# A change to a kernel

A Trainium2 kernel in raw Bass. Each change is traced through the code before it is run; then its result is given, and at the end why.

## The inputs

From the reference program:

~~~python
D_MODEL = 1024
BATCH = 1
SEQ = 256
DEPTH = 4
N_MIXERS = 3
GRID_W = 64
D_FF = 2816
NORM_EPS = 1e-6
HG_HEADS = 8
HG_DK = D_MODEL // HG_HEADS
HG_DV = D_MODEL // HG_HEADS
HG_CHUNK = 16
NA_HEADS = 16
NA_HEAD_DIM = D_MODEL // NA_HEADS
NA_WIN_R = 8
NA_WIN_C = 16
MLA_HEADS = 16
MLA_Q_LORA = 768
MLA_KV_LORA = 256
MLA_NOPE = 64
MLA_ROPE = 32
MLA_V = 64
ROPE_THETA = 10000.0
Q_BLOCK = 128
N_A = (DEPTH + 2) // 3
N_B = (DEPTH + 1) // 3
N_C = DEPTH // 3
NEG_INF = -1e30
DEPTH_2 = 2
HEAD_DIM = 64
CONV_CH = 256
CONV_K = 31
SC_CH = 256
SC_K = 3
SWA_Q_HEADS = 4
SWA_KV_HEADS = 2
WINDOW = 128
BLOCK = 128
FOX_HEADS = 4
N_BUCKETS = 32
MAX_DISTANCE = 128
N_BRANCH = 4
EPS = 1e-6
NEG_INF_2 = -1e30
SWA_COLS = (SWA_Q_HEADS + 2 * SWA_KV_HEADS) * HEAD_DIM
FOX_COLS = 3 * FOX_HEADS * HEAD_DIM + FOX_HEADS
SPLITS = tuple(int(s) for s in np.cumsum(_SIZES)[:-1])
IN_COLS = int(sum(_SIZES))
_drawn_inputs = setup_inputs
def setup_inputs(seed=0):
    out = dict(first_inputs(seed))
    for name, value in second_inputs(seed + 1).items():
        if name != "x":
            out[name + "_2"] = value
    return out
def setup_inputs(seed=0):
    import zlib
    import numpy as np
    out = dict(_drawn_inputs(seed))
    spreads = {}
    factors = {'na_q_norm': 8.0,
     'na_k_norm': 8.0,
     'mla_q_a_norm': 8.0,
     'mla_kv_a_norm': 8.0,
     'mla_q_norm': 8.0,
     'mla_k_norm': 8.0,
     'conf_dw_b_2': 4.549,
     'conf_ln_g_2': 45.752,
     'conf_ln_b_2': 113.125,
     'swa_q_norm_2': 50.442,
     'swa_k_norm_2': 56.626,
     'swa_sink_2': 200.0,
     'fox_q_norm_2': 54.164,
     'fox_k_norm_2': 58.955,
     'ffn2_norm_2': 12.257,
     'rel_bias_2': 49.096,
     'ffn1_norm_2': 8.0,
     'b_forget_2': 28.056,
     'mix_norm_2': 2.68}
    for name, (base, spread) in spreads.items():
        noise = np.random.default_rng([zlib.crc32(name.encode()), seed]).standard_normal(out[name].shape)
        drawn = base * np.exp(spread * noise) if base else spread * noise
        out[name] = __import__('jax').numpy.asarray(drawn.astype(out[name].dtype))
    for name, factor in factors.items():
        out[name] = (out[name] * factor).astype(out[name].dtype)
    return out
~~~

## The kernel

This version passes the check below. Parts that the changes do not touch are left out, as marked.

~~~python
from contextlib import ExitStack
import numpy as np
import concourse.bass as bass
from concourse import mybir
F32 = mybir.dt.float32
F32R = mybir.dt.float32r
BF16 = mybir.dt.bfloat16
U8 = mybir.dt.uint8
ACT = mybir.ActivationFunctionType
ALU = mybir.AluOpType
AX_X = mybir.AxisListType.X
P = 128
T = 256
TT = T // P
# ... lines 15 to 21 left out
LOW = 3
TURN = 6
SPARE = 2
TILES = 16
SLAB = TILES * P
NEG = -1e30
HG_HEADS = 8
# ... lines 29 to 36 stand in the diff
NA_HEADS = 16
NA_DIM = 64
GRID_W = 64
NA_WIN_C = 16
NA_RPB = (15, 31)
MLA_HEADS = 16
MLA_Q = 768
# ... lines 44 to 57 left out
def plan():
    at, out = 0, []
    for kind in MIXERS:
# ... lines 61 to 64 left out
        out.append((ffn1, mix, ffn2))
    return out, at
STAGES, SLABS = plan()
def gate_sigmoids():
    done, out = 0, []
    for kind in MIXERS:
        done += FI
        if kind == "hg":
            out.append(done + HG_HEADS)
# ... lines 74 to 77 left out
PARAMS = {}
def _params():
    at = 0
    for name, width in (
        [(f"norm{l}_{s}", KC) for l in range(LAYERS_1 + LAYERS_2) for s in range(3)]
# ... lines 83 to 93 left out
CONSTS = {}
# ... lines 95 to 108 left out
    def up(self, sem, n=1):
        self[sem] = self.get(sem, 0) + n
        return self[sem]
    def now(self, sem):
        return self.get(sem, 0)
def build(nc, W, PRM, CST, START, RPB, XIN, OUT, TOE_ROWS, TOE):
    ctx = ExitStack()
    with ctx:
        def sb(name, shape, dt=F32):
            return ctx.enter_context(nc.sbuf_tensor(name, shape, dt))
        def sem(name):
            return ctx.enter_context(nc.semaphore(name))
# ... lines 121 to 148 left out
        work = sb("work", [P, 10 * KC * T])
        acc = [ctx.enter_context(nc.psum_tensor(f"acc{i}", [P, 2, T], F32)) for i in range(4)]
        wide = ctx.enter_context(nc.psum_tensor("wide", [P, 4, 2, T], F32))
        prod, stat = [wide[:, 0], wide[:, 2]], [wide[:, 1], wide[:, 3]]
# ... lines 153 to 183 left out
        evac = sem("evac")
# ... lines 185 to 187 left out
        sq_taken = sem("sq_taken")
        root_ready = sem("root_ready")
        spread_done = sem("spread_done")
        sum_ready = sem("sum_ready")
        stat_done = sem("stat_done")
        var_ready = sem("var_ready")
        guess_ready = sem("guess_ready")
        rstd_ready = sem("rstd_ready")
        norm_ready = sem("norm_ready")
        gate_ready = sem("gate_ready")
        tree_ready = sem("tree_ready")
        keys_ready = sem("keys_ready")
        tree_done = sem("tree_done")
        tree_taken = sem("tree_taken")
        forget_ready = sem("forget_ready")
        copied = sem("copied")
        mix_taken = sem("mix_taken")
        mix_ready = sem("mix_ready")
# ... lines 206 to 215 left out
        ot_high = sem("ot_high")
# ... lines 217 to 221 left out
        def par(name, i=0, n=1, p=P):
            a, _ = PARAMS[name]
# ... lines 224 to 247 left out
        def half64(h):
            return slice(64 * (h % 2), 64 * (h % 2) + 64)
        def part32(h):
            return slice(32 * (h % 4), 32 * (h % 4) + 32)
# ... lines 252 to 256 left out
        hg_v = region(9).rearrange("p (a n) -> p a n", a=TT)
        hg_sg = [hg_f[b // 2][:, 2 * (b % 2):2 * (b % 2) + 2, :] for b in range(4)]
        hg_km = act3(0)
        hg_o, hg_sq = act3(0), act3(3)
# ... lines 261 to 297 left out
        def _(sp):
# ... lines 299 to 343 left out
        def _(pe):
            c = Counts()
            n_prod = [0]
# ... lines 347 to 358 left out
            def bank():
                n = n_prod[0]
                n_prod[0] += 1
                if n >= 2:
                    pe.wait_ge(evac, n - 1)
                return prod[n % 2]
# ... lines 365 to 400 left out
            def project(s, rhs=operand, **kw):
                slab_in(s)
                chunks(bank(), s, rhs, **kw).then_inc(slab_done, 1)
            def opening(s, low_early):
                b = bank()
# ... lines 406 to 420 left out
                b = bank()
# ... lines 422 to 431 left out
            def project_tokens(s, n_slabs, cols, k_per_slab):
                out = [bank() for _ in range(TT)]
                k = 0
                for j in range(n_slabs):
                    slab_in(s + j)
                    ks = list(range(k, min(k + k_per_slab, KC)))
                    for i, kk in enumerate(ks):
                        for tt in range(TT):
                            tok = slice(tt * P, (tt + 1) * P)
# ... lines 441 to 445 left out
            def value_part(out, s, part):
                slab_in(s)
                for i in range(4):
                    k = 4 * part + i
                    for tt, tok in enumerate(slice(t * P, (t + 1) * P) for t in range(TT)):
# ... lines 451 to 454 left out
            def ffn(s0, low_early):
                def gate(out, s):
                    for n in range(2):
                        for k in range(KC):
                            wh, wl = tile_of(s, n * KC + k)
                            nc.tensor.matmul(out[:, n, :, :], wh, xs[:, :, k, :], start=(k == 0), stop=False, skip_group_check=True)
                            last = nc.tensor.matmul(out[:, n, 0, :], wl, xh[:, k, :], start=False, stop=(k == KC - 1), skip_group_check=True)
                    return last
                def down(s, f, opens=False, final=False):
                    for n in range(KC):
                        for k in range(2):
                            last = three(acc[n // 2][:, n % 2, :], tile_of(s, 2 * n + k),
# ... lines 467 to 471 left out
                base, hids = n_prod[0], c.now(hid_ready)
                assert base % 2 == 0
                opening(s0, low_early)
                if s0 == 0:
                    pe.wait_ge(start_loaded, 16)
                    nc.tensor.matmul(acc[0][0:SWA_HEADS, :, :].rearrange("p a t -> p (a t)"), par("relb", 0, SWA_HEADS, BUCKETS),
                                     start_const[0:BUCKETS, HOT:HOT + 2 * T], start=True, stop=True).then_inc(toe_row, 1)
                first = s0 + 2
                for u in range(2):
# ... lines 481 to 483 left out
                    gate(gates, s).then_inc(slab_done, 1)
                    slab_in(s + 1)
                    pe.wait_ge(evac, base + 2 * u + 2)
                    gate(ups, s + 1).then_inc(slab_done, 1)
# ... lines 488 to 492 left out
                with pe.Fori(1, (FI - 1) // 2) as i:
                    for u in range(2):
# ... lines 495 to 497 left out
                        gate(gates, s).then_inc(slab_done, 1)
                        pe.wait_ge(low_ready, i * TURN + (s + 2))
                        pe.wait_ge(evac, i * 4 + (base + 2 * u + 2))
                        gate(ups, s + 1).then_inc(slab_done, 1)
# ... lines 502 to 504 left out
                n_prod[0] += 2 * (FI - 1)
# ... lines 506 to 511 left out
            def attention(kind, heads, scores, values):
                probs, probsT = buffers[kind]
                pairs = heads // 2
                exps = c.now(exp_done)
                c.up(exp_done, heads)
                def step(i, between=None):
                    if i == 2:
                        pe.wait_ge(evac, n_prod[0])
                    if i < pairs:
# ... lines 521 to 523 left out
                        for tt in range(TT):
                            for n in range(terms):
                                for u in range(2):
                                    lhs, rhs = scores(2 * i + u, tt)[n]
                                    last = nc.tensor.matmul(acc[2 * (i % 2) + u][:, tt, :], lhs, rhs, start=(n == 0),
# ... lines 529 to 531 left out
                    if i >= 3:
# ... lines 533 to 536 left out
                        for kt in range(TT):
                            for u in range(2):
                                last = nc.tensor.matmul(stat[pair % 2][half64(u), 0, :], values(2 * pair + u, kt), probsT[u][:, kt, :],
# ... lines 540 to 543 left out
                    if 2 <= i < pairs + 2:
                        for u in range(2):
                            pe.wait_ge(p_ready, c.up(p_ready))
                            for kt in range(TT):
                                for tt in range(TT):
                                    last = nc.tensor.transpose(prod[u][:, kt, tt * P:(tt + 1) * P],
# ... lines 550 to 552 left out
            def hg(s):
# ... lines 554 to 557 left out
                def sums(name):
                    n = TREE_STEP[name]
                    if n >= 2:
                        kind, g = TREE_STEPS[n - 2]
# ... lines 562 to 567 left out
                    return acc[2 * (n % 2):2 * (n % 2) + 2]
                def heads_of(g):
                    return [(h, h - g * GROUP) for h in range(g * GROUP, (g + 1) * GROUP)]
                def toks():
                    return [slice(tt * P, (tt + 1) * P) for tt in range(TT)]
                def own_tokens(g):
                    pe.wait_ge(tree_ready, b_grown + GROWN["own", g])
                    out = sums(("own", g))
                    for h, i in heads_of(g):
                        for tok in toks():
                            last = nc.tensor.matmul(out[i // 2][:, i % 2, tok], hg_ks[:, h, tok], hg_q[:, h, tok], start=True, stop=True)
                    last.then_inc(tree_done, 1)
                def level(n, g):
                    half = HALVES[n]
                    if n:
                        pe.wait_ge(keys_ready, c.up(keys_ready))
                    out = sums((n, g))
                    for h, i in heads_of(g):
                        for tok in toks():
                            o = out[i // 2][:, i % 2, tok]
                            if n:
                                last = nc.tensor.matmul(o, hg_km[:, h, tok], sides(hg_qy[:, h, tok], half), start=True, stop=True)
                                continue
                            o4 = o.rearrange("p (b two l) -> p b two l", two=2, l=half)
                            for keys, queries, side in ((hg_kg, hg_qf, 1), (hg_kx, hg_qy, 0)):
                                q4 = queries[:, h, tok].rearrange("p (b two l) -> p b two l", two=2, l=half)
                                last = nc.tensor.matmul(o4[:, :, side, :], keys[:, h, tok], q4[:, :, side, :],
                                                        start=True, stop=True, skip_group_check=True)
                    last.then_inc(tree_done, 1)
                def across(g):
                    lo, hi = toks()
                    pe.wait_ge(tree_ready, b_grown + GROWN[6, g])
                    out = sums(("across", g))
                    for h, i in heads_of(g):
                        nc.tensor.matmul(out[i // 2][:, i % 2, hi], hg_kg[:, h, lo], hg_qf[:, h, hi], start=True, stop=True)
                        last = nc.tensor.matmul(out[i // 2][:, i % 2, lo], hg_kx[:, h, hi], hg_qy[:, h, lo], start=True, stop=True)
                    last.then_inc(tree_done, 1)
                def outputs(g):
                    out = sums(("out", g))
                    for h, i in heads_of(g):
                        for tt, tok in enumerate(toks()):
                            o = out[i // 2][:, i % 2, tok]
                            nc.tensor.matmul(o, hg_v[:, tt, h * P:(h + 1) * P], hg_ad[:, h, tok], start=True, stop=False)
                            last = nc.tensor.matmul(o, hg_v[:, 1 - tt, h * P:(h + 1) * P], hg_ao[:, h, tok], start=False, stop=True)
                    last.then_inc(tree_done, 1)
                def output_sums(g):
                    b = stat_bank()
                    for j in range(2):
                        pe.wait_ge(sq_ready, c.up(sq_ready))
                        for i in range(2):
                            at = 2 * j + i
                            last = nc.tensor.matmul(b[0:32, 0, :], con("whole", 6 - 2 * at, 32), hg_sq[:, GROUP * g + at, :],
                                                    start=(at == 0), stop=(at == 3))
                    last.then_inc(stat_done, 1)
                    return (n_stat[0] - 1) % 2
                def out_product(s, part, u):
                    if u == 0:
                        slab_in(s)
# ... lines 626 to 644 stand in the diff
                for n in range(1, 6):
                    project(s + 6 + n)
                    level(n, 0)
# ... lines 648 to 684 stand in the diff
                c.up(mix_taken, 2)
                out_product_by_chunks(s + 22, 1)
                for u in range(2):
                    out_product(s + 23, 1, u)
            def head_sums(kind, j, b):
                pe.wait_ge(sq_ready, c.up(sq_ready))
# ... lines 691 to 695 left out
            def spread(q, chunks_out):
                for chunk, out in chunks_out:
                    g, at = chunk // 4, chunk % 4
                    a, _ = CONSTS["spread"]
                    rows = slice(32 * g, 32 * g + 8)
                    last = nc.tensor.matmul(out, cst[rows, a + at * P:a + (at + 1) * P], guess[rows, q, 0:T], start=True, stop=True)
                last.then_inc(spread_done, 1)
            def spread_heads(q):
                pe.wait_ge(root_ready, c.up(root_ready))
                for j in range(4):
                    spread(q, [(2 * j + i, acc[j][:, i, :]) for i in range(2)])
            def na(s):
                opening(s, False)
                normed = c.now(norm_ready)
# ... lines 710 to 723 left out
                out = [bank() for _ in range(TT)]
# ... lines 725 to 727 left out
                pe.wait_ge(norm_ready, normed + 4)
# ... lines 729 to 732 left out
                out = [bank() for _ in range(TT)]
                value_part(out, s + 10, 0)
                pe.wait_ge(norm_ready, c.up(norm_ready, 8))
# ... lines 736 to 742 left out
            def spread_ropes(q, g, chunks_out):
                for at, out in chunks_out:
                    a, _ = CONSTS["spread"]
                    rows = slice(32 * g, 32 * g + 8)
                    last = nc.tensor.matmul(out, cst[rows, a + 2 * P * at:a + 2 * P * (at + 1):2], guess[rows, q, 0:T], start=True, stop=True)
                last.then_inc(spread_done, 1)
            def mla(s):
                mixes, norms = c.now(mix_ready), c.now(norm_ready)
                c.up(mix_ready, 9 + 2)
                c.up(norm_ready, 1 + 4 + 2 + 2)
                def up(s):
                    project(s, mixed, k_chunks=6)
                def keys_and_values(s):
                    slab_in(s)
                    for u in range(2):
                        chunks(bank(), s, lambda k: mixed(6 + k), k_chunks=2, first=8 * u).then_inc(mid_done, 1)
                        b = bank()
                        for tt in range(TT):
                            tok = slice(tt * P, (tt + 1) * P)
# ... lines 762 to 764 left out
                def rotate(mixed_by_now, sources):
                    pe.wait_ge(mix_ready, mixes + mixed_by_now)
                    b = bank()
# ... lines 768 to 798 left out
                pe.wait_ge(norm_ready, norms + 1)
# ... lines 800 to 810 left out
                q0, b = n_stat[0] % 2, stat_bank()
# ... lines 812 to 814 left out
                for j in range(4):
                    spread(qk, [(2 * j + i, acc[j][:, i, :]) for i in range(2)])
                up(s + 9)
                query_sums(0, b, 1)
                for g in range(2):
                    pe.wait_ge(norm_ready, norms + 1 + g + 1)
                    spread_ropes(qk, g, [(i, acc[g][:, i, :]) for i in range(2)])
# ... lines 822 to 824 left out
                q1, b = n_stat[0] % 2, stat_bank()
# ... lines 826 to 828 left out
                ropes = bank()
                roped = n_prod[0]
                spread_ropes(q0, 0, [(i, ropes[:, i, :]) for i in range(2)])
                for j in range(2):
                    spread(q0, [(2 * j + i, acc[2 + j][:, i, :]) for i in range(2)])
                up(s + 12)
                query_sums(1, b, 1)
                pe.wait_ge(norm_ready, norms + 1 + 4 + 2 + 2)
# ... lines 837 to 841 left out
                def second_half():
                    pe.wait_ge(root_ready, c.up(root_ready))
                    b = bank()
                    spread_ropes(q1, 0, [(i, b[:, i, :]) for i in range(2)])
                    for j in range(2):
                        b = bank()
                        spread(q1, [(2 * j + i, b[:, i, :]) for i in range(2)])
                    pe.wait_ge(evac, n_prod[0])
# ... lines 850 to 859 left out
            def branches(s):
# ... lines 861 to 872 left out
                normed, copies = c.now(norm_ready), c.now(pt_ready)
                c.up(norm_ready, 5)
                pe.wait_ge(var_ready, n_stat[0])
                def scores(i, norms):
                    pe.wait_ge(norm_ready, normed + norms)
# ... lines 878 to 880 left out
                    for tt in range(TT):
                        for n in range(terms):
                            for u in range(2):
                                lhs, rhs = br_scores(2 * i + u, tt)[n]
                                last = nc.tensor.matmul(acc[2 * (i % 2) + u][:, tt, :], lhs, rhs, start=(n == 0), stop=(n == terms - 1))
                                if tt == TT - 1 and n == terms - 1:
                                    last.then_inc(s_done, 1)
                def turn(i):
                    for u in range(2):
                        pe.wait_ge(p_ready, c.up(p_ready))
                        for kt in range(TT):
                            for tt in range(TT):
                                last = nc.tensor.transpose(acc[2 * (i % 2) + u][:, kt, tt * P:(tt + 1) * P],
# ... lines 894 to 904 left out
                def branch(s, br):
                    slab_in(s)
                    for j in range(4):
                        last = chunks(bank(), s, lambda k: mixed(2 * br + k), k_chunks=2, first=4 * j)
# ... lines 909 to 955 left out
            def br_scores(h, tt):
                tok = slice(tt * P, (tt + 1) * P)
# ... lines 958 to 976 left out
        def _(act):
# ... lines 978 to 999 left out
            def ahead(s, n=1):
                for j in range(s + HIGH, s + n + HIGH):
                    if j < SLABS + SPARE:
                        split(j)
# ... lines 1004 to 1010 left out
            def complete(gain, signal, s=None, slabs=(0, 1, 2, 3)):
                for j in range(4):
                    act.wait_ge(signal, c.up(signal))
                    for k in (2 * j, 2 * j + 1):
                        high_part(k, gain).then_inc(xh_ready, 1)
                    pair = slice(2 * j, 2 * j + 2)
# ... lines 1017 to 1059 left out
            def attention(heads, kind, sign=1.0):
                probs, probsT = buffers[kind]
                tables("natural_log_exp_and_others")
                pairs = heads // 2
                def step(i):
                    for u in range(2):
                        h = 2 * i + u
                        if 2 <= i < pairs + 2:
                            act.wait_ge(t_done, c.up(t_done))
                            nc.scalar.activation(probsT[u], prod[u][:, :, :], ACT.Copy).then_inc(pt_ready, 1)
                        if i < pairs:
                            act.wait_ge(logits_ready, c.up(logits_ready))
                            st = small[:, h % 4, :]
                            for tt in range(TT):
                                last = nc.scalar.activation(probs[h % 4][:, tt, :], acc[h % 4][:, tt, :], ACT.Exp, bias=st[:, tt:tt + 1], scale=sign,
# ... lines 1075 to 1080 left out
            def hg(s, which, gain):
# ... lines 1082 to 1094 left out
                def keys(n, g):
                    act.wait_ge(tree_ready, b_grown + GROWN[n - 1, g])
                    part = slice(g * GROUP, (g + 1) * GROUP)
                    out = hg_km[:, part, :].rearrange("p c (b two l) -> p (c b) two l", two=2, l=HALVES[n])
                    src = sides(hg_kg[:, part, :].rearrange("p c t -> p (c t)"), HALVES[n])
                    nc.scalar.activation(out, src, ACT.Copy).then_inc(keys_ready, 1)
                def copy(name, out):
                    n = TREE_STEP[name]
                    act.wait_ge(tree_done, b_done + n + 1)
                    for i in range(2):
                        b = 2 * name[1] + i
                        last = nc.scalar.activation(out[:, 2 * b:2 * b + 2, :], acc[2 * (n % 2) + i][:, :, :], ACT.Copy)
                    last.then_inc(copied, 1)
                def output_squares(g):
                    n = TREE_STEP["out", g]
                    act.wait_ge(tree_done, b_done + n + 1)
                    for i in range(2):
# ... lines 1112 to 1120 stand in the diff
                    ahead(s + j)
                    forget(j // 2, j % 2)
                for j in range(4, 6):
                    ahead(s + j)
                    c.up(evac)
                ahead(s + 6)
                forget(0, 2)
                copy(("own", 0), hg_ad)
                for n in range(1, 6):
                    keys(n, 0)
                    ahead(s + 6 + n)
                    if n <= 3:
                        forget((n + 0) // 2, 2 + n % 2)
                    else:
                        c.up(evac)
                skip_stat()
# ... lines 1137 to 1168 stand in the diff
                c.up(tree_ready, len(GROWN))
                c.up(tree_done, len(TREE_STEPS))
                complete(gain, evac, s + 20, (None, 2, None, 3))
            def head_square(kind, j, src, taken=None):
                if taken is not None:
                    act.wait_ge(sq_taken, taken)
                act.wait_ge(evac, c.up(evac))
                square(squares_at[kind][j % 2], src)
            def na(s, gain):
                root(T)
                base = c.now(sq_taken)
                taken = {2: base + 1, 3: base + 2, 4: base + 3, 6: base + 4, 7: base + 5}
                for j in range(8):
                    ahead(s + j)
                    head_square("na", j, (na_q if j < 4 else na_k)[:, 2 * (j % 4):2 * (j % 4) + 2, :], taken.get(j))
# ... lines 1184 to 1254 left out
            def branches(s, gain, l):
# ... lines 1256 to 1279 left out
                def exponents(i):
                    tables("natural_log_exp_and_others")
                    for h in (2 * i, 2 * i + 1):
                        act.wait_ge(logits_ready, c.up(logits_ready))
                        st = small[:, h % 4, :]
                        for tt in range(TT):
                            last = nc.scalar.activation(probs[h % 4][:, tt, :], acc[2 * (i % 2) + h % 2][:, tt, :], ACT.Exp, bias=st[:, tt:tt + 1],
# ... lines 1287 to 1291 left out
                def turned(i):
                    for u in range(2):
                        act.wait_ge(t_done, c.up(t_done))
                        nc.scalar.activation(probsT[u], acc[2 * (i % 2) + u][:, :, :], ACT.Copy).then_inc(pt_ready, 1)
# ... lines 1296 to 1298 left out
                def gate(g):
                    at = 8 * (0, 1, 2, 0)[g // 4] + 2 * (g % 4)
                    sigmoid(br_g[:, at:at + 2, :], (gs, hid)[(g + g // 13) % 2][:, :, :])
# ... lines 1302 to 1310 left out
                gate(0)
                gate(1)
# ... lines 1313 to 1317 left out
                gate(2)
                gate(3)
# ... lines 1320 to 1325 left out
                gate(4)
                ahead(s + 18)
                gate(5)
                output_high(3)
                for g in range(6, 12):
                    ahead(s + 13 + g)
                    gate(g)
# ... lines 1333 to 1338 left out
                gate(12)
                root(T)
                ahead(s + 28)
                gate(13)
# ... lines 1343 to 1346 left out
                gate(14)
                ahead(s + 30)
                gate(15)
                c.up(evac, 4)
                for j in range(4):
                    pair = slice(2 * j, 2 * j + 2)
# ... lines 1353 to 1387 left out
        def _(dve):
            c = Counts()
            n_prod = [0]
# ... lines 1391 to 1395 left out
            def own(ins, signal):
                ins.then_inc(signal, 1)
                dve.wait_ge(signal, c.up(signal))
            def product(s=None):
                n = n_prod[0]
                n_prod[0] += 1
# ... lines 1402 to 1405 left out
                return prod[n % 2]
# ... lines 1407 to 1410 left out
            def lows(s, n=1):
                for j in range(s + LOW, s + n + LOW):
                    if j < SLABS + SPARE:
                        dve.wait_ge(slab_done, j + 1 - LOW)
                        low_of(j)
            def half_low(s, part, signal):
# ... lines 1417 to 1419 left out
                v.tensor_tensor(low[:, s % LOW, cols], raw[:, s % RAW, cols], high[:, s % HIGH, cols].bitcast(F32),
                                ALU.subtract).then_inc(signal, 1)
# ... lines 1422 to 1441 left out
            def split(src, at, n, signal, out=None):
                h, rest = out or (xh, xl)
                link(v.tensor_copy(h[:, at:at + n, :], src))
                own(v.tensor_tensor(rest[:, at:at + n, :], src, h[:, at:at + n, :].bitcast(F32), ALU.subtract), signal)
# ... lines 1446 to 1465 left out
            def scaled(out, bank, factor=None):
                if factor is None:
                    own(v.tensor_tensor(out, bank, over(rstd[:, :], 2), ALU.mult), evac)
                else:
                    own(v.scalar_tensor_tensor(out, bank, factor, over(rstd[:, :], 2), ALU.mult, ALU.mult), evac)
            def columns(q=None):
# ... lines 1472 to 1475 left out
                own(v.tensor_copy(rstdT[:, :], stat[q][:, 0, 0:TT]), var_ready)
            def values(s, out, cols, at=0):
                for tt in range(TT):
                    b = product(s)
                    own(v.tensor_scalar(out[:, tt, at:at + cols], b[:, :, :].rearrange("p a t -> p (a t)")[:, 0:cols],
                                        rstdT[:, tt:tt + 1], None, ALU.mult), evac)
# ... lines 1482 to 1497 left out
            def ffn(s0, gain, low_early, between=None):
# ... lines 1499 to 1513 left out
                if s0 == 0:
                    dve.wait_ge(toe_row, 1)
                    v.tensor_copy(toe_rows, acc[0][0:SWA_HEADS, :, :].rearrange("p a t -> p (a t)")).then_inc(toe_rows_done, 1)
                lows(s0)
                dve.wait_ge(vec_step, c.up(vec_step))
                own(v.tensor_tensor(hid[:, :, :], product(s0 + 1)[:, :, :], sg[:, :, :], ALU.mult), evac)
# ... lines 1520 to 1552 left out
                n_prod[0] += 2 * (FI - 1)
                if between:
                    between()
                for j in range(4):
# ... lines 1557 to 1561 left out
                    ins = v.scalar_tensor_tensor(pair, acc[j][:, :, :], 0.5, pair, ALU.mult, ALU.add)
# ... lines 1563 to 1572 left out
            def attention(heads, kind, bias=None):
                probs, _ = buffers[kind]
                pairs = heads // 2
                def largest(h):
                    st, b = small[:, h % 4, :], acc[h % 4][:, :, :]
# ... lines 1578 to 1593 left out
                def step(i):
                    for u in range(2):
                        if i < pairs:
                            largest(2 * i + u)
                        if 1 <= i <= pairs:
# ... lines 1599 to 1605 left out
            def head_norms(outs):
                for j, (out, gain) in enumerate(outs):
                    dve.wait_ge(spread_done, c.up(spread_done))
                    v.scalar_tensor_tensor(out, out, par(gain), acc[j][:, :, :], ALU.mult, ALU.mult).then_inc(norm_ready, 1)
                    c.up(norm_ready)
            def hg(s, which, gain):
# ... lines 1612 to 1620 left out
                def decayed(b):
                    dve.wait_ge(forget_ready, b_forget + 4 * (b // 2) + 3 + b % 2)
                    pair = slice(2 * b, 2 * b + 2)
# ... lines 1624 to 1633 left out
                def grow(n, g):
                    half = HALVES[n]
                    nb = half_size // (2 * half)
                    if n == 0:
                        total[g] = [of_group(f, g) for f in hg_f]
                    pairs = pairs_of[g] = [t[:, 0:2 * nb].rearrange("p (b two) -> p b two", two=2) for t in total[g]]
                    dve.wait_ge(tree_done, b_done + TREE_STEP[n, g] + 1)
                    dve.wait_ge(vec_step, c.now(vec_step))
                    for a, side, t in ((hg_qf, 1, pairs[0]), (hg_qy, 0, pairs[1]), (hg_kg, 0, pairs[0]), (hg_kx, 1, pairs[1])):
                        blocks = of_group(a, g).rearrange("p (b two l) -> p b two l", two=2, l=half)[:, :, side, :]
                        factor = t[:, :, 1 - side].unsqueeze(2).to_broadcast([P, nb, half])
                        last = v.tensor_tensor(blocks, blocks, factor, ALU.mult)
                    last.then_inc(tree_ready, 1)
                    c.up(tree_ready)
                def taken(n, g):
                    half = HALVES[n]
                    nb = half_size // (2 * half)
                    pairs = pairs_of[g]
                    if half < HALVES[-1]:
                        if n % 2 == 0:
                            spare = of_group(hg_ks, g)
                            new = [spare[:, d * half_size // 2:d * half_size // 2 + nb] for d in range(2)]
                        else:
                            new = [of_group(f, g)[:, 0:nb] for f in hg_f]
                        for d in range(2):
                            last = v.tensor_tensor(new[d], pairs[d][:, :, 0], pairs[d][:, :, 1], ALU.mult)
                        last.then_inc(vec_step, 1)
                        c.up(vec_step)
                        total[g] = new
                    if n == 0:
                        dve.wait_ge(copied, b_copied + COPIES["own", g])
                    dve.wait_ge(tree_taken, c.now(tree_taken))
                    mask = levels[:, n, :].unsqueeze(1).to_broadcast([P, GROUP, P])
                    for i in range(2):
                        b = 2 * g + i
                        last = v.copy_predicated(halves(hg_ad[:, 2 * b:2 * b + 2, :]), mask, halves(acc[2 * (TREE_STEP[n, g] % 2) + i][:, :, :]))
                    last.then_inc(tree_taken, 1)
                    c.up(tree_taken)
                def gate(j):
                    if j > 16:
                        dve.wait_ge(gate_ready, c.up(gate_ready))
                    scaled(gs[:, :, :], product(s + j)[:, :, :])
                    c.up(sig_ready)
                def gated_outputs(g):
                    n = TREE_STEP["out", g]
                    dve.wait_ge(vec_step, c.now(vec_step))
                    for i in range(2):
                        b = 2 * g + i
                        dve.wait_ge(sq_ready, c.up(sq_ready))
                        last = v.scalar_tensor_tensor(hg_o[:, 2 * b:2 * b + 2, :], acc[2 * (n % 2) + i][:, :, :],
                                                      par(f"hg_g{HG_LAYERS[which]}"), hg_sg[b], ALU.mult, ALU.mult)
                    own(last, mix_taken)
# ... lines 1686 to 1697 stand in the diff
                        v.tensor_tensor(ol[:, pair, :], hg_o[:, pair, :], oh[:, pair, :].bitcast(F32), ALU.subtract).then_inc(mix_ready, 2)
                        c.up(mix_ready, 2)
                def part_sum(j):
                    b = product(None if j % 2 == 0 else s + 20 + j // 2)
                    pair = x[:, 2 * j:2 * j + 2, :]
                    own(v.tensor_tensor(pair, pair, b[:, :, :], ALU.add), evac)
# ... lines 1704 to 1712 left out
                grow(0, 0)
                taken(0, 0)
                for n in range(1, 6):
                    if n < 4:
                        forget(6 + n)
                    else:
                        query(6 + n, n - 2)
                    grow(n, 0)
                    if n >= 4:
                        decayed(n - 2)
# ... lines 1723 to 1774 stand in the diff
                c.up(forget_ready, 8)
                residual(s + 20, gain, halves=True)
            def na(s, gain):
                token_norm(s)
                def pair(out, m):
                    return out[:, 2 * m:2 * m + 2, :]
                for j in range(8):
# ... lines 1782 to 1784 left out
                    if j == 5:
                        inverse_root(q, T, signal=root_ready, rows=64)
# ... lines 1787 to 1794 left out
                inverse_root(k, T, signal=root_ready, rows=64)
                values(s + 9, na_v, 2 * T, 0)
# ... lines 1797 to 1802 left out
                values(s + 11, na_v, 2 * T, 2 * T)
# ... lines 1804 to 1809 left out
            def mla(s, gain):
                def evacuated(out, bank, row):
                    own(v.tensor_tensor(out, bank[:, :, :], over(row, 2), ALU.mult), evac)
# ... lines 1813 to 1819 left out
                def values_of(m):
# ... lines 1821 to 1823 left out
                    own(last, evac)
                def rotation(src, dst, n):
                    dve.wait_ge(rot_done, c.up(rot_done))
                    b = prod[n_prod[0] % 2]
                    n_prod[0] += 1
                    own(v.tensor_tensor(gs[:, 0:n, :], b[:, 0:n, :], over(con("sin"), n), ALU.mult), evac)
                    link(v.tensor_tensor(sg[:, 0:n, :], src, over(con("cos"), n), ALU.mult))
                    link(v.tensor_tensor(dst, gs[:, 0:n, :], sg[:, 0:n, :], ALU.add))
                def normed(out, gain, bank, signal=norm_ready):
                    dve.wait_ge(spread_done, c.up(spread_done))
                    if gain is None:
                        ins = v.tensor_tensor(out, out, bank[:, :, :], ALU.mult)
                    else:
                        ins = v.scalar_tensor_tensor(out, out, par(gain), bank[:, :, :], ALU.mult, ALU.mult)
                    ins.then_inc(signal, 1)
                    c.up(signal)
# ... lines 1840 to 1856 left out
                inverse_root(q, T, ml_rkv, norm_ready)
                lows(s + 3)
                latent_lows(4, 5)
                own(v.tensor_tensor(ml_krr, product(s + 4)[:, 0, :], rstd[:, :], ALU.mult), evac)
                own(v.tensor_scalar(ml_kr[:, 0, :], ml_krr, par("mla_kr"), None, ALU.mult), mix_ready)
# ... lines 1862 to 1878 left out
                inverse_root(k, T, signal=root_ready, rows=64)
# ... lines 1880 to 1882 left out
                for m in range(4):
                    normed(pair(ml_kn, m), "mla_kn", acc[m])
                evacuated(pair(ml_qn, 1), product(s + 9), ml_rq)
                lows(s + 9)
                for g in range(2):
                    dve.wait_ge(spread_done, c.up(spread_done))
                    v.tensor_tensor(pair(ml_kr, g), over(ml_krot, 2), acc[g][:, :, :], ALU.mult).then_inc(norm_ready, 1)
                    c.up(norm_ready)
# ... lines 1891 to 1893 left out
                inverse_root(q, T, signal=root_ready, rows=32)
# ... lines 1895 to 1899 left out
                b = prod[n_prod[0] % 2]
                n_prod[0] += 1
                normed(pair(ml_qr, 0), None, b, evac)
                for m in range(2):
                    normed(pair(ml_qn, m), "mla_qn", acc[2 + m])
# ... lines 1905 to 1911 left out
                inverse_root(q, T, signal=root_ready, rows=32)
                step(2)
                for j in range(3):
                    b = prod[n_prod[0] % 2]
                    n_prod[0] += 1
                    normed(*((pair(ml_qr, 1), None, b) if j == 0 else (pair(ml_qn, 1 + j), "mla_qn", b)), signal=evac)
# ... lines 1918 to 1920 left out
            def branches(s, l, gain):
# ... lines 1922 to 1926 left out
                pairs = [(br_q[:, 0:2, :], f"swq{l}"), (br_k[:, 0:2, :], f"swk{l}"), (br_q[:, 2:4, :], f"fxq{l}"), (br_k[:, 2:4, :], f"fxk{l}")]
                for j in range(5):
                    if j < 4:
                        scaled(pairs[j][0], product(s + j)[:, :, :])
                    else:
                        own(v.tensor_tensor(br_x, product(s + 4)[0:FOX_HEADS, 0, :], rstd[0:FOX_HEADS, :], ALU.mult), evac)
# ... lines 1933 to 1936 left out
                inverse_root(q, T, signal=root_ready, rows=64)
                values(s + 6, br_v, 3 * P)
                lows(s + 5, 2)
                head_norms(pairs)
                link(v.tensor_scalar(br_x, br_x, par(f"bf{l}", 0, 1, FOX_HEADS), None, ALU.add))
                link(v.tensor_scalar(br_ncum, br_x, -1.0, None, ALU.mult))
                own(v.tensor_tensor(br_cum, br_x, br_ncum, ALU.max), aux_ready)
# ... lines 1944 to 1948 left out
                own(v.tensor_scalar(br_ncum, br_l, -1.0, None, ALU.mult), norm_ready)
                probs, _ = buffers["branches"]
                def largest(i):
                    for h in (2 * i, 2 * i + 1):
                        st, mx, b = small[:, h % 4, :], small[:, 4 + h % 4, 0:2], acc[2 * (i % 2) + h % 2][:, :, :]
# ... lines 1954 to 1985 left out
                def taps(n):
                    for k in range(taps_done[0], taps_done[0] + n):
# ... lines 1988 to 1990 left out
                        else:
                            own(last, mix_ready)
# ... lines 1993 to 1997 left out
                own(v.tensor_tensor(br_u[:, :, UPAD:UPAD + T], product(s + 8)[:, :, :], sg[:, :, :], ALU.mult), evac)
# ... lines 1999 to 2005 left out
                own(v.tensor_tensor(br_t[:, :, SPAD:SPAD + T], product(s + 10)[:, :, :], hid[:, :, :], ALU.mult), evac)
# ... lines 2007 to 2013 left out
                def gate(s, g):
                    if g >= 2:
                        dve.wait_ge(sig_ready, sigmoids + (g if g == 13 else g - 1))
                    scaled((gs, hid)[(g + g // 13) % 2][:, :, :], product(s)[:, :, :])
# ... lines 2018 to 2157 left out
        def _(pool):
            def gates(sigmoids):
                for b in range(4):
                    pool.wait_ge(sig_ready, sigmoids + b + 1)
                    nc.gpsimd.tensor_tensor(hg_sg[b], gs[:, :, :], sg[:, :, :], ALU.mult).then_inc(gate_ready, 1)
# ... lines 2163 to 2179 left out
            for l in range(LAYERS_2):
# ... lines 2181 to 2185 left out
                for k in range(1, CONV_K):
# ... lines 2187 to 2189 left out
                    ins = nc.gpsimd.tensor_tensor(out, out, br_tap, ALU.add)
# ... lines 2191 to 2401 left out
~~~

## The check

Each version is built for the chip and then run in the instruction-level simulator with its race detector on. The run must end, and the outputs must be finite and agree with the reference within bounds. A version can fail by a data race, a semaphore race, a deadlock, NaN or inf, wrong values, a read of memory that it has not written, or a refusal by the build. The simulator fills memory that was never written with NaN and refuses most reads of bytes that still belong to an earlier tile.

## Change 1, to the kernel above

~~~diff
--- before.py
+++ after.py
@@ -29,8 +29,8 @@
 HG_LAYERS = (0, 3)
 HALVES = (1, 2, 4, 8, 16, 32, 64)
 GROUP = HG_HEADS // 2
-TREE_STEPS = ([("own", 0)] + [(n, 0) for n in range(7)] + [("own", 1), ("across", 0)] + [(n, 1) for n in range(4)]
-              + [("out", 0)] + [(n, 1) for n in range(4, 7)] + [("across", 1), ("out", 1)])
+TREE_STEPS = ([("own", 0)] + [(n, 0) for n in range(6)] + [("own", 1), (6, 0), (0, 1), (1, 1), ("across", 0)]
+              + [(n, 1) for n in range(2, 5)] + [("out", 0), (5, 1), (6, 1), ("across", 1), ("out", 1)])
 TREE_STEP = {name: n for n, name in enumerate(TREE_STEPS)}
 GROWN = {name: n + 1 for n, name in enumerate([("own", 0)] + [(n, 0) for n in range(6)] + [("own", 1), (6, 0)] + [(n, 1) for n in range(7)])}
 COPIES = {("own", 0): 1, ("own", 1): 2, ("across", 0): 3, ("across", 1): 4}
@@ -626,19 +626,21 @@
                     chunks(bank(), s, lambda k: mixed(GROUP * part + k), k_chunks=GROUP, first=8 * u).then_inc(slab_done if u else mid_done, 1)
                 def out_product_by_chunks(s, part):
                     slab_in(s)
-                    banks = [bank() for _ in range(2)]
+                    banks = []
                     for k in range(GROUP):
                         pe.wait_ge(mix_ready, c.up(mix_ready))
                         for u in range(2):
+                            if k == 0:
+                                banks.append(bank())
                             for n in range(2):
                                 last = three(banks[u][:, n, :], tile_of(s, 8 * u + GROUP * n + k), mixed(GROUP * part + k),
                                              n == 0 and k == 0, True, skip_group_check=True)
                             if k == GROUP - 1:
                                 last.then_inc(slab_done if u else mid_done, 1)
-                def output_spread(q):
+                def output_spread(q, g):
                     pe.wait_ge(root_ready, c.up(root_ready))
                     for j in range(2):
-                        b = bank()
+                        b = acc[j] if g else bank()
                         spread(q, [(2 * j + i, b[:, i, :]) for i in range(2)])
                 own_tokens(0)
                 level(0, 0)
@@ -648,37 +650,38 @@
                 token_columns()
                 out = [bank() for _ in range(TT)]
                 value_part(out, s + 12, 0)
+                own_tokens(1)
                 level(6, 0)
-                own_tokens(1)
+                level(0, 1)
                 value_part(out, s + 13, 1)
+                level(1, 1)
                 across(0)
-                level(0, 1)
                 out = [bank() for _ in range(TT)]
                 value_part(out, s + 14, 0)
-                level(1, 1)
+                level(2, 1)
                 value_part(out, s + 15, 1)
-                level(2, 1)
+                level(3, 1)
                 project(s + 16)
-                level(3, 1)
+                level(4, 1)
                 outputs(0)
                 project(s + 17)
                 q0 = output_sums(0)
-                level(4, 1)
+                level(5, 1)
                 project(s + 18)
-                level(5, 1)
-                output_spread(q0)
+                output_spread(q0, 0)
+                level(6, 1)
                 project(s + 19)
-                level(6, 1)
+                across(1)
                 pe.wait_ge(mix_ready, c.up(mix_ready, GROUP))
                 out_product(s + 20, 0, 0)
-                across(1)
-                out_product(s + 20, 0, 1)
                 pe.wait_ge(copied, b_copied + COPIES["across", 1])
                 outputs(1)
+                out_product(s + 20, 0, 1)
+                q1 = output_sums(1)
                 out_product(s + 21, 0, 0)
-                q1 = output_sums(1)
+                output_spread(q1, 1)
                 out_product(s + 21, 0, 1)
-                output_spread(q1)
+                c.up(norm_ready, 2)
                 c.up(tree_ready, len(GROWN))
                 c.up(tree_taken, 14)
                 c.up(copied, len(COPIES))
@@ -1112,9 +1115,10 @@
                         b = 2 * g + i
                         square(hg_sq[:, 2 * b:2 * b + 2, :], acc[2 * (n % 2) + i][:, :, :])
                 def output_highs(g):
+                    signal = norm_ready if g else evac
                     for i in range(2):
                         pair = slice(2 * (2 * g + i), 2 * (2 * g + i) + 2)
-                        act.wait_ge(evac, c.up(evac))
+                        act.wait_ge(signal, c.up(signal))
                         nc.scalar.activation(oh[:, pair, :], hg_o[:, pair, :], ACT.Copy).then_inc(ot_high, 1)
                 root(T)
                 for j in range(4):
@@ -1137,32 +1141,34 @@
                 keys(6, 0)
                 ahead(s + 12)
                 copy(("own", 1), hg_ad)
+                keys(1, 1)
                 ahead(s + 13)
                 copy(("across", 0), hg_ao)
                 c.up(evac, 2)
-                keys(1, 1)
+                keys(2, 1)
                 ahead(s + 14)
-                keys(2, 1)
+                keys(3, 1)
                 ahead(s + 15)
                 c.up(evac, 2)
-                for n in range(3, 7):
-                    keys(n, 1)
-                    ahead(s + 13 + n)
-                    if n > 3:
+                for n in range(4, 8):
+                    if n < 7:
+                        keys(n, 1)
+                    ahead(s + 12 + n)
+                    if n > 4:
                         act.wait_ge(gate_ready, c.up(gate_ready))
                     sigmoid(sg[:, :, :], gs[:, :, :])
+                    if n == 6:
+                        output_highs(0)
+                    if n == 4:
+                        output_squares(0)
                     if n == 5:
-                        output_highs(0)
-                    if n == 3:
-                        output_squares(0)
-                    if n == 4:
                         root(T, 32)
                 c.up(gate_ready)
                 tables("natural_log_exp_and_others")
                 copy(("across", 1), hg_ao)
-                ahead(s + 20)
                 output_squares(1)
                 root(T, 32)
+                ahead(s + 20)
                 c.up(evac, 4)
                 output_highs(1)
                 ahead(s + 21)
@@ -1686,12 +1692,12 @@
                 def output_root(q):
                     inverse_root(q, T, signal=root_ready, rows=32)
                 def normed_outputs(g):
-                    pairs = [slice(2 * b, 2 * b + 2) for b in (2 * g, 2 * g + 1)]
-                    for pair in pairs:
+                    for i in range(2):
+                        pair = slice(2 * (2 * g + i), 2 * (2 * g + i) + 2)
                         dve.wait_ge(spread_done, c.up(spread_done))
-                        y = prod[n_prod[0] % 2]
-                        n_prod[0] += 1
-                        own(v.tensor_tensor(hg_o[:, pair, :], hg_o[:, pair, :], y[:, :, :], ALU.mult), evac)
+                        y = acc[i] if g else prod[n_prod[0] % 2]
+                        n_prod[0] += 1 - g
+                        own(v.tensor_tensor(hg_o[:, pair, :], hg_o[:, pair, :], y[:, :, :], ALU.mult), norm_ready if g else evac)
                 def remainders(g):
                     for pair in (slice(2 * b, 2 * b + 2) for b in (2 * g, 2 * g + 1)):
                         dve.wait_ge(ot_high, c.up(ot_high))
@@ -1723,52 +1729,52 @@
                     lows(s + 6 + n)
                     taken(n, 0)
                 columns()
+                lows(s + 12)
                 grow(6, 0)
-                lows(s + 12)
                 taken(6, 0)
-                values(s + 13, hg_v, 2 * T, 0)
-                lows(s + 13)
                 grow(0, 1)
                 taken(0, 1)
+                values(s + 13, hg_v, 2 * T, 0)
                 grow(1, 1)
+                taken(1, 1)
+                lows(s + 13)
+                grow(2, 1)
+                taken(2, 1)
                 lows(s + 14)
-                taken(1, 1)
                 values(s + 15, hg_v, 2 * T, 2 * T)
-                grow(2, 1)
+                grow(3, 1)
+                taken(3, 1)
                 lows(s + 15)
-                taken(2, 1)
                 gate(16)
-                grow(3, 1)
+                grow(4, 1)
+                taken(4, 1)
                 lows(s + 16)
-                taken(3, 1)
                 gate(17)
                 q = variance(T, P, rows=32)
-                grow(4, 1)
+                grow(5, 1)
                 dve.wait_ge(gate_ready, c.now(gate_ready) + 1)
                 gated_outputs(0)
                 output_root(q)
+                gate(18)
+                normed_outputs(0)
+                taken(5, 1)
+                grow(6, 1)
                 lows(s + 17)
-                gate(18)
-                taken(4, 1)
-                normed_outputs(0)
-                grow(5, 1)
                 remainders(0)
-                taken(5, 1)
+                taken(6, 1)
                 gate(19)
-                grow(6, 1)
-                taken(6, 1)
+                lows(s + 18)
                 part_sum(0)
-                lows(s + 18)
+                dve.wait_ge(gate_ready, c.up(gate_ready))
+                gated_outputs(1)
                 part_sum(1)
                 lows(s + 19)
-                dve.wait_ge(gate_ready, c.up(gate_ready))
-                gated_outputs(1)
-                part_sum(2)
                 q = variance(T, P, rows=32)
                 output_root(q)
-                part_sum(3)
+                part_sum(2)
                 normed_outputs(1)
                 remainders(1)
+                part_sum(3)
                 lows(s + 20, 2)
                 c.up(tree_done, len(TREE_STEPS))
                 c.up(copied, len(COPIES))
~~~

### Trace

**Step 1. Hunks in order.**
- `TREE_STEPS`: reorders steps 7 to 19. This moves TREE_STEP indices and the acc pair (even: acc[0:2], odd: acc[2:4]). GROWN and COPIES stay.
- PE `out_product_by_chunks`: takes its prod banks lazily. `output_spread(q, g)` uses acc[0], acc[1] for g=1.
- PE hg body: new order, and `c.up(norm_ready, 2)` added.
- ACT `output_highs`: waits `norm_ready` for g=1 and evac for g=0.
- ACT hg body: keys and `ahead` move.
- DVE `normed_outputs`: for g=1 reads acc[i], increments norm_ready, leaves n_prod alone.
- DVE hg body: new order of grow, taken, lows, gates, part sums.

**Step 2. Does PE order equal TREE_STEPS?** The list is 0 own0, 1..6 (0..5,0), 7 own1, 8 (6,0), 9 (0,1), 10 (1,1), 11 across0, 12 (2,1), 13 (3,1), 14 (4,1), 15 out0, 16 (5,1), 17 (6,1), 18 across1, 19 out1. PE issues own_tokens(1), level(6,0), level(0,1), level(1,1), across(0), level(2..4,1), outputs(0), level(5,1), level(6,1), across(1), outputs(1). They agree.

**Step 3. Does GROWN still describe tree_ready?** DVE grows (6,0) and then (0..6,1), giving 9, 10..16. The own1 increment (8) must fall between grow(5,0) and grow(6,0). Its line is left out, but `decayed(3)` sits there and is untouched. own_tokens(1) waits 8, so running before level(6,0) needs nothing later.

**Step 4. Bank reuse.** Step 9 (acc[2:4]) needs own1 copied: ACT does keys(6,0), ahead(s+12), copy. Step 10 needs (6,0) taken; step 11 needs (0,1) taken; step 13 needs across0 copied; step 17 needs out0 consumed; step 19 needs (6,1) taken. The body of the wait in `sums` is partly left out, but it looks up `TREE_STEPS[n - 2]`. DVE's taken order, 0..6 per group, is unchanged.

**Step 5. First half of group 1 for a cycle.** ACT keys(1,1) waits 10, from grow(0,1), which waits tree_done for step 9, level(0,1). That follows level(6,0) and the own1 copy. level(1,1) then needs keys(1,1) and taken(6,0), both upstream. values(s+13) needs the product of slab s+13, issued before level(1,1). `lows(s + 12)` supplies slab s+15 and needs slab s+12 done, which precedes own_tokens(1). No cycle.

**Step 6. Middle trip.** ACT n=4: keys(4,1) after grow(3,1), ahead(s+16), sigmoid of gate 16, squares of out0. PE: level(4,1), outputs(0), project(s+17), output_sums(0). DVE: grow(4,1), taken, lows(s+16), gate(17), variance, grow(5,1). grow(5,1) needs level(5,1), whose keys come at ACT n=5 before `root(T, 32)`. Step 16 needs taken(4,1), already done. outputs(0) reads hg_v columns 0..511, written by values(s+13) before taken(3,1), which step 15 awaits. This chain runs forward only.

**Step 7. Last trip.** DVE: output_root, gate(18), normed_outputs(0), taken(5,1), grow(6,1). PE spread follows project(s+18), then level(6,1). remainders(0) raises mix_ready by 4, which matches `c.up(mix_ready, GROUP)`. outputs(1) waits the across1 copy, after sigmoid 19. squares(1) precede `ahead(s + 20)`, whose slab is now finished only after outputs(1); the move fits. The lazy second bank in `out_product_by_chunks` waits for part_sum(3), which depends on out_product(s+21,0,1), issued earlier. It closes.

**Step 8. evac and n_prod.** From gate 16 on, DVE's evac order is 16, 17, 18, two normed(0), 19, part_sum 0..3. PE's bank order is project 16, 17, 18, two spreads, 19, four out products. Group 1's spread leaves both counts, so parity shifts by two and holds. ACT has highs(0) after the third sigmoid and `c.up(evac, 4)` afterwards: equal.

**Step 9. Spread into acc[0], acc[1].** Step 18 last used them, and PE waited `COPIES["across", 1]` before outputs(1). out1 sits in acc[2:4]. Each acc is a 2 x 256 fp32 tile, 2 KiB, one bank, so DVE reading acc[0] while PE writes acc[1] touches different banks. VectorE may take one PSUM input, as the Trainium skill states for PSUM; hg_o is SBUF.

**Step 10. Aliases.** hg_km and hg_o are both act3(0). gated_outputs(g) follows the last level of its group. hg_sg lives in hg_f heads 0..3, dead after grow(6,0); group 1 totals use heads 4..7 if of_group slices by head (that line is left out).

**Step 11. Is every norm_ready count right?** PE adds 2 per hg, and na and mla add 8 and 9 on PE (`c.up(norm_ready, 8)` there, `1 + 4 + 2 + 2`). DVE counts through `own` and its own ups. ACT counts only at `act.wait_ge(signal, c.up(signal))`, twice per hg. `HG_LAYERS = (0, 3)`, so na and mla lie between. Layer 0: ACT waits 1 and 2, correct. By layer 3 the semaphore stands at 2 + 8 + 9 = 19 or more. If ACT's own Counts is still at 2, its waits are 3 and 4, long since met.

**Step 12. Does ACT count na and mla anywhere?** Lines 1184 to 1254 (the rest of ACT's na, and mla) are left out, so this is not settled. The printed producers and consumers of those increments are DVE `head_norms` and `normed`, and PE `pe.wait_ge(norm_ready, normed + 4)` and `norms + 1 + g + 1`. No printed ACT line of the passing code waits on norm_ready, and the diff adds no ACT tally in na or mla.

**Step 13. What would follow?** In layer 3 ACT's output_highs(1) comes after `root(T, 32)` and ahead(s+20). These order it after gated_outputs(1) through the variance. Nothing else orders it after normed_outputs(1), which multiplies hg_o in place after PE's spread. ACT's read of hg_o[4:8] would then be unordered with DVE's write: a data race, and with it unnormalised highs.

**Step 14. Weighing.** The tree order, bank reuse, evac counts and acc spread close. The one fault the printed lines support is ACT's stale norm_ready count in the second hg layer, conditional on unseen ACT lines not tallying it. The forecast is a data race on hg_o there.

Verdict before the run: it fails with a data race (chance of passing: 42 in 100).

### Result

The version failed with a data race.

~~~text
RaceCondition: Single-core race (core 0)
WRITE(work) without proper synchronization with prior op READ(work) which is Activation instruction #990, but this WRITE is only synchronized with Activation instructions through #988.
Prior Instruction I-18501 : ACT Activation wait:S[norm_ready]>=3 out=[dt.float32r@ends_set+1024:[[4096, 128], [1, 512]]] in=[dt.float32@work_set+1024:[[20480, 128], [1, 512]], 0, 1, 0] func=ActivationFunctionType.Copy  update:S[ot_high]++1
Current Instruction I-22427 : DVE TensorTensor wait:S[spread_done]>=27 out=[dt.float32@work_set+1024:[[20480, 128], [1, 512]]] in=[dt.float32@work_set+1024:[[20480, 128], [1, 512]], dt.float32@acc0_set:[[512, 128], [1, 512]]] op=AluOpType.mult  update:S[norm_ready]++1
~~~

## Trying a fix

Steps 11 to 13 found it: ACT Activation #990 waits `S[norm_ready]>=3` in the second hg layer, so `hg_o` at work+1024 is read before DVE's multiply from acc0. ACT must count na's 8 and mla's 9; `na` runs once between the hg layers.

~~~diff
--- before.py
+++ after.py
@@ -1183,4 +1183,5 @@
             def na(s, gain):
                 root(T)
+                c.up(norm_ready, 8 + 1 + 4 + 2 + 2)
                 base = c.now(sq_taken)
                 taken = {2: base + 1, 3: base + 2, 4: base + 3, 6: base + 4, 7: base + 5}
~~~

ACT's count becomes 2 + 17 = 19 before the second hg layer, so its waits are 20 and 21, exactly the two increments of `normed_outputs(1)`. The first layer keeps 1 and 2. A total too high would deadlock, but PE's tallies of 8 and 9 match the printed producers. The remaining risk is a left-out ACT use in the branches or a second fault hidden behind this race; both look small, since the first hg layer ran clean. Chance of passing: 87 in 100.

The patched version passed the check.

The pass confirms that ACT's tally lacked exactly 17 increments; it was not run on a chip. The patch cures the fault and gives up nothing of the change, but the mla count sits by hand in `na`, where ACT's own `mla` would be its natural place. "PE's tallies of 8 and 9 match the printed producers" holds only for the 9: na's calls of `head_norms` are left out. That `na` runs once between the hg layers also rests on left-out lines.

## Why change 1 failed

A wait for at least a count on a semaphore like `norm_ready`, which one engine raises and nothing clears, orders the reader after an increment only if its number includes every earlier increment of that semaphore, by any layer; this comes from the code. The earlier kernel waited on `evac`, whose skipped increments ACT counted (`c.up(evac, 2)`). By the Trainium skill's overview, engines run independently and unsynchronised access is a real hazard, so a chip could take `oh` from unnormalised `hg_o`.

The trace in hindsight. The forecast of a data race was right. Step 11 decided it, and its 19 recounts.

Step 1 is false: "reorders steps 7 to 19". The old and new lists agree at steps 12 and 13 and from step 16 on, so only 7 to 11, 14 and 15 change.

Step 12 is false: "The printed producers and consumers of those increments are DVE `head_norms` and `normed`" plus two PE waits. In mla, `inverse_root(q, T, ml_rkv, norm_ready)` gives 1 and the `ml_kr` loop 2, and `c.up(norm_ready, 8)` is another PE wait.

Steps 11 to 13 rested on left-out ACT lines; the message settled the tally and the patched version's pass bears out the 17. Step 13's ordering through `root`, and steps 3, 4 and 10 in part, rest on left-out bodies too.

To carry over. When a wait moves to a semaphore that other layers also increment, check that the waiting engine's own tally counts all of those increments that come before the one it waits for, and trace the second use of the layer, not only the first.
